# A change to a kernel

A Trainium2 kernel in raw Bass. Each change is traced through the code before it is run; then its result is given, and at the end why.

## The inputs

From the reference program:

~~~python
D_MODEL = 1024
BATCH = 1
SEQ = 512
DEPTH = 2
CHUNK = 64
Q_BLOCK = 128
EPS = 1e-6
MLA_HEADS = 6
MLA_Q_RANK = 256
MLA_KV_RANK = 128
MLA_NOPE = 64
MLA_ROPE = 32
MLA_V = 64
ROPE_THETA = 10000.0
DIFF_HEADS = 6
DIFF_QK = 32
DIFF_V = 2 * DIFF_QK
CH_HEADS = 4
CH_HD = 64
CH_LEFT = 8
CH_BAND = (CH_LEFT + 1) * CHUNK
REL_MAX = 256
N_REL = REL_MAX + CHUNK
MLA_WIDTH = MLA_HEADS * MLA_V
DIFF_WIDTH = DIFF_HEADS * DIFF_V
CH_WIDTH = CH_HEADS * CH_HD
MIX_WIDTH = MLA_WIDTH + DIFF_WIDTH + CH_WIDTH
IN_MLA = MLA_Q_RANK + MLA_KV_RANK + MLA_ROPE
IN_DIFF = 2 * DIFF_HEADS * 2 * DIFF_QK + DIFF_HEADS * DIFF_V
IN_CH = 3 * CH_WIDTH
IN_WIDTH = IN_MLA + IN_DIFF + IN_CH
D_FF = 2816
CONV_W = 3
DEPTH_2 = 1
N_HEADS_ATTN = 8
HEAD_DIM = 64
D_ATTN = N_HEADS_ATTN * HEAD_DIM
D_SSM = D_MODEL // 2
SSM_GROUP = 16
N_SSM_GROUPS = D_SSM // SSM_GROUP
SSM_STATE = 64
DT_MIN = 1e-3
DT_MAX = 1e-1
N_EXPERT_GROUPS = 4
EXPERTS_PER_GROUP = 8
TOP_K = 2
D_EXPERT = D_MODEL // 4
def setup_inputs(seed=0):
    out = dict(first_inputs(seed))
    for name, value in second_inputs(seed + 1).items():
        if name != "x":
            out[name + "_2"] = value
    return out
def setup_inputs(seed=0):
    import zlib
    import numpy as np
    out = dict(_drawn_inputs(seed))
    spreads = {}
    factors = {'mla_q_norm': 3.001,
     'mla_kv_norm': 2.957,
     'diff_norm': 3.172,
     'mla_out_norm': 2.887,
     'chunk_out_norm': 4.49,
     'norm_mix_g_2': 2.827,
     'q_norm_g_2': 7.855,
     'k_norm_g_2': 5.667,
     'ssm_A_re_2': 64.0,
     'ssm_B_im_2': 2.765,
     'ssm_C_re_2': 2.673,
     'b_router_group_2': 29.057,
     'b_router_expert_2': 8.0,
     'ssm_C_im_2': 2.835,
     'norm_ffn_g_2': 3.905}
    for name, (base, spread) in spreads.items():
        noise = np.random.default_rng([zlib.crc32(name.encode()), seed]).standard_normal(out[name].shape)
        drawn = base * np.exp(spread * noise) if base else spread * noise
        out[name] = __import__('jax').numpy.asarray(drawn.astype(out[name].dtype))
    for name, factor in factors.items():
        out[name] = (out[name] * factor).astype(out[name].dtype)
    return out
~~~

## The kernel

This version passes the check below. Parts that the changes do not touch are left out, as marked.

~~~python
import math
from contextlib import ExitStack
import concourse.bass as bass
from concourse import mybir
F32 = mybir.dt.float32
F32R = mybir.dt.float32r
I32 = mybir.dt.int32
ALU = mybir.AluOpType
ACT = mybir.ActivationFunctionType
AX_X = mybir.AxisListType.X
P = 128
T = 512
D = 1024
KD = D // P
NQ = T // P
LAYERS = 2
# ... lines 17 to 24 left out
CH_SCALE = CH_HD ** -0.5
# ... lines 26 to 28 left out
SLOT = 2 * KD * P
# ... lines 30 to 55 left out
PAR = {}
# ... lines 57 to 63 left out
CON = {}
# ... lines 65 to 137 left out
FINAL, FFN2 = 2 * LAYERS, 2 * LAYERS + 1
X_PARTS = 4
def squares_at(i, k, part=0):
    return SQUARES_AT[i] + ((2 * k + part) if i == FINAL else k) + 1
def sums_at(i, k, part=0):
    return SUMS_AT[i] + ((2 * (k - 1) + part) if i == FINAL else k - 1) + 1
# ... lines 144 to 173 left out
EG, EPG = 4, 8
NE = EG * EPG
DE = D // 4
NR = EG + NE
# ... lines 178 to 187 left out
EXPERT_WORDS = KD * 2 * DE + 2 * D
CON2 = {}
_at = 0
for _name, _n in (("mix_norm", KD), ("ffn_norm", KD), ("q_gain", 1), ("k_gain", 1), ("b_forget", 1), ("d_skip", YT),
                  ("a_re", ST), ("a_im", ST), ("log_dt", ST), ("w_f", KD * FH), ("w_router", KD * NR), ("b_router", NR),
                  ("causal", P), ("before", P), ("place", 2 * NQ), ("base", NE), ("falling", NE), ("index", P), ("partition", 1), ("spare", 1), ("more_at", LISTS)):
    CON2[_name] = (_at, _at + _n)
# ... lines 195 to 210 left out
W2_SPLITS, H2_SPLITS = LAYERS * (BLOCKS_PROJ + BLOCKS_OUT + JF + BLOCKS_FFN_OUT), LAYERS * 3 * KD
# ... lines 212 to 214 left out
RING0 = LAYERS * LAYER_BLOCKS // RING * 16
assert LAYERS * LAYER_BLOCKS % RING == 0
# ... lines 217 to 227 left out
def second_outputs():
    out = [("norm2", 0), ("norm2", 1)]
# ... lines 230 to 237 left out
        out.append(MID_TILES[FIRST_QK + t])
        if t == 1:
            out += [("C", ST - 2), ("C", ST - 1), ("f", 0)]
        elif t >= 2:
            out.append(("qk_sum", t - 2))
    out += [("qk_sum", 6), ("glu", 0), ("qk_sum", 7)]
# ... lines 244 to 251 stand in the diff
PLACE2 = {name: n + 1 for n, name in enumerate(SECOND_OUT)}
SECOND0 = (LAYERS + 1) * PER_LAYER
def done2(*name):
    return SECOND0 + PLACE2[name]
def last_use2(n):
    if n == B2_U:
# ... lines 258 to 274 left out
assert TILE_OF_PAIR == tuple(k for lo, hi in OUT_NORM_TILES for k in range(lo, hi))
def build(nc, a, out):
    with ExitStack() as ctx:
# ... lines 278 to 292 left out
        con2 = sb("con2", [P, CON2_W])
# ... lines 294 to 369 left out
        def square_tiles(i, part=0):
            if i == FFN2:
                return late_square[:, 0:T], (late_square[:, T:2 * T], rstd[:, 0, :])
            if part:
                return rstd[:, 0, :], (sum_tiles[3], sum_tiles[4])
            return sum_tiles[0], (sum_tiles[1], sum_tiles[2])
# ... lines 376 to 405 left out
        for n in range(BLOCKS_OUT2):
            lo = (1 - n % 2) * SLOT
# ... lines 408 to 411 left out
        ht = [ring[tc // 2][:, tc % 2 * D:(tc % 2 + 1) * D] for tc in range(NQ)]
# ... lines 413 to 419 left out
        xgt = rstd.rearrange("p c t -> p (c t)")
# ... lines 421 to 427 left out
        rs = sb("rs", [P, 24, NQ])
        logits = sb("logits", [P, NQ, NR])
# ... lines 430 to 445 left out
        bank = [ctx.enter_context(nc.psum_tensor(f"bank{b}", [P, T], F32)) for b in range(8)]
        def c(name, n=None):
            lo, hi = CON[name]
            return con[:, lo:hi] if n is None else con[:, lo + n:lo + n + 1]
        def c2(name, n=None):
            lo, hi = CON2[name]
            return con2[:, lo:hi] if n is None else con2[:, lo + n:lo + n + 1]
        def g(name, n):
            lo = PAR[name][0]
            return par[:, lo + n:lo + n + 1]
        pe_done = sem("pe_done")
# ... lines 457 to 462 left out
        summed = sem("summed")
# ... lines 464 to 472 left out
        squares = sem("squares")
        logs = sem("logs")
        rstd_ready = sem("rstd_ready")
        normed = sem("normed")
# ... lines 477 to 527 left out
        qk_filled = sem("qk_filled")
# ... lines 529 to 555 left out
        x_added2 = sem("x_added2")
        r_step = sem("r_step")
# ... lines 558 to 560 left out
        block_expert = sem("block_expert")
        turned_out = sem("turned_out")
# ... lines 563 to 573 left out
        x_turned = sem("x_turned")
# ... lines 575 to 592 left out
        def _(sp):
# ... lines 594 to 605 left out
            for l in range(LAYERS):
# ... lines 607 to 611 left out
                if l == 0:
                    sp.dma_start(con2[:], a["con2"]).then_inc(con2_in, 16)
# ... lines 614 to 642 left out
            def load2(n, src):
                if n >= RING:
                    sp.wait_ge(pe_done, done2(*last_use2(n - RING)))
                else:
                    sp.wait_ge(pe_done, done(LAYERS - 1, *last_use(n - RING + LAYER_BLOCKS)))
                sp.dma_start(ring[n % RING][:], src).then_inc(arrived[n % RING], 16)
            load2(B2_U, a["w2_in"][0])
            sp.wait_ge(pe_done, done(LAYERS - 1, *last_use(B2_S - RING + LAYER_BLOCKS)))
# ... lines 651 to 665 left out
            def load_down(e):
                slot = e % FIXED_SLOTS
                sp.dma_start(expert_part(e, KD * 2 * DE, 2 * D), a["experts"][e, :, KD * 2 * DE:]).then_inc(expert_down_in[slot], 16)
# ... lines 669 to 680 left out
            sp.wait_ge(pe_done, done2("norm2", 2))
# ... lines 682 to 685 left out
            for n in range(SPARE):
# ... lines 687 to 692 left out
                sp.dma_start(expert_part(NE + n, KD * 2 * DE, 2 * D), a["experts"][e, :, KD * 2 * DE:]).then_inc(expert_down_in[slot], 16)
# ... lines 694 to 719 left out
        def _(pe):
            order = []
            def finish(ins, *name):
                order.append(name)
                return ins.then_inc(pe_done, 1)
# ... lines 725 to 727 left out
            def norm_sum(i, dst, *name, part=0):
                acc, pair = square_tiles(i, part)
                pe.wait_ge(summed, sums_at(i, KD - 2, part))
                pe.matmul(dst[:], c("ones"), acc, start=True, stop=False)
                pe.wait_ge(squares, squares_at(i, KD - 1, part))
                finish(pe.matmul(dst[:], c("ones"), pair[(KD - 1) % 2], start=False, stop=True), *name)
            pe.sem_inc(pe_done, PER_LAYER)
            pe.wait_ge(con_in, 16)
            for l in range(LAYERS):
                if l:
                    norm_sum(l * 2, bank[7], "norm", 0)
                else:
                    for k in range(KD):
                        pe.wait_ge(squares, squares_at(0, k))
# ... lines 742 to 773 left out
                def token_tile(b, tc):
# ... lines 775 to 777 left out
                    tok = slice(tc * P, (tc + 1) * P)
# ... lines 779 to 949 left out
            def mid_tile(i):
# ... lines 951 to 963 left out
                if name == "v":
                    for tc in range(2 * (i % 2), 2 * (i % 2) + 2):
                        part_, tok = dst[:, tc % 2 * 256:(tc % 2 + 1) * 256], slice(tc * P, (tc + 1) * P)
# ... lines 967 to 1040 left out
            for m in range(KD):
# ... lines 1042 to 1045 left out
                for k in range(YT):
                    if m == 0:
                        pe.wait_ge(h_split, SSM_SPLIT + k + 1)
                    ins = three2(bank[m % 2][:], n, slice((m % 4 * YT + k) * P, (m % 4 * YT + k + 1) * P),
                                 h_low[:, 4 + k, :], us_high[:, k, :], k == 0, k == YT - 1)
                finish(ins, "pssm", m)
            for name in attention2_order():
                step, n = name[0], name[1]
                if step == "scores2":
# ... lines 1055 to 1064 left out
                    finish(pe.matmul(s[:, 0:nk], qa[:, hd, i * P:(i + 1) * P], ka[:, hd, 0:nk], start=True, stop=True),
                           "scores2", n)
                elif step == "turn2":
# ... lines 1068 to 1071 left out
                    for kc in range(i + 1):
                        ins = pe.transpose(bank[3 + n % 2][:, kc * P:(kc + 1) * P], probs2[:, n % PBUF2, kc * P:(kc + 1) * P], c("ident"))
                    finish(ins, "turn2", n)
                else:
# ... lines 1076 to 1084 left out
                    finish(ins, "heads2", n, kc)
            for m in range(KD):
                n = B2_PATTN + m // 4
                pe.wait_ge(w_split, REST_SPLIT + m // 4 + 2)
                if m >= 2:
                    pe.wait_ge(mix_step, m - 1)
                for k in range(4):
                    if m == 0:
                        pe.wait_ge(h_split, ATTN_SPLIT + k + 1)
# ... lines 1094 to 1099 stand in the diff
                if m >= 2:
                    pe.wait_ge(x_added2, m - 1)
                for k in range(KD):
                    if m == 0:
                        pe.wait_ge(h_split, MIXED_SPLIT + k + 1)
# ... lines 1105 to 1125 stand in the diff
                ins = pe.matmul(bank[0][:, 0:NE], c("ones"), rt[:, 4, j, :], start=j == 0, stop=j == NQ - 1)
            finish(ins, "count", 0)
            for tc in range(NQ):
                for j in range(tc + 1):
                    ins = pe.matmul(bank[1][:, tc * NE:(tc + 1) * NE], c("ones") if j < tc else c2("before"), rt[:, 4, j, :],
                                    start=j == 0, stop=j == tc)
                finish(ins, "rank", tc)
            pe.wait_ge(chosen_at, 2)
            for n in range(2 * NQ):
                ins = pe.matmul(bank[2][:, 0:LISTS], chosen[:, n * P:(n + 1) * P],
                                chosen[:, 2 * NQ * P + n * LISTS:2 * NQ * P + (n + 1) * LISTS],
                                start=n == 0, stop=n == 2 * NQ - 1)
            finish(ins, "lists", 0)
            pe.wait_ge(block_expert, 1)
            finish(pe.matmul(bank[3][0:1, 0:LISTS], block_f[:, 0:1], con[:, CON["ident"][0]:CON["ident"][0] + LISTS],
                             start=True, stop=True), "experts", 0)
            assert order == SECOND_OUT
            def x_turn(p):
                if isinstance(p, int):
                    pe.wait_ge(gathered[p % 2], p // 2 * 16 + 16)
                else:
                    pe.wait_ge(gathered_more, p * 16 - 16 * STEPS)
                rows = xg[p % 2 if isinstance(p, int) else 0]
                for hf in range(2):
                    if not (isinstance(p, int) and p == 0):
                        pe.wait_ge(x_turned, p * 2 + (hf - 1))
                    for k in range(4):
                        ins = pe.transpose(bank[hf][:, k * P:(k + 1) * P], rows[:, (4 * hf + k) * P:(4 * hf + k + 1) * P], c("ident"))
                    ins.then_inc(x_turn_done, 1)
            def gate_up(p, at=None):
                pe.wait_ge(x_turned, p * 2 + 2)
# ... lines 1157 to 1165 left out
                for k in range(KD):
                    if at is None:
                        for s in range(2):
                            ins = pe.matmul(bank[2][s * ROWS:(s + 1) * ROWS, :], xgt[:, k * P + s * ROWS:k * P + (s + 1) * ROWS],
                                            expert_part(2 * p + s, k * 2 * DE, 2 * DE), start=k == 0, stop=k == KD - 1)
                    else:
                        ins = pe.matmul(bank[2][:], xgt[:, k * P:(k + 1) * P], experts[:, bass.ds(at + k * 2 * DE, 2 * DE)],
                                        start=k == 0, stop=k == KD - 1)
                ins.then_inc(gated, 1)
            def h_turn(p):
                pe.wait_ge(hidden, p + 1)
                for k in range(2):
                    ins = pe.transpose(bank[4][:, k * P:(k + 1) * P], hh[:, 1, k * P:(k + 1) * P], c("ident"))
                ins.then_inc(h_turn_done, 1)
            def down(p, at=None):
# ... lines 1181 to 1190 left out
                for hf in range(2):
                    for k in range(2):
                        w = KD * 2 * DE + k * D + hf * T
                        if at is None:
                            for s in range(2):
                                ins = pe.matmul(bank[5 + hf][s * ROWS:(s + 1) * ROWS, :], hgt[:, k * P + s * ROWS:k * P + (s + 1) * ROWS],
# ... lines 1197 to 1234 left out
        def _(pool):
# ... lines 1236 to 1278 left out
            for l in range(LAYERS):
# ... lines 1280 to 1289 left out
                with pool.Fori(l * (ST // LAYERS), (l + 1) * (ST // LAYERS)) as st:
# ... lines 1291 to 1294 left out
            pool.wait_ge(pe_done, done(LAYERS - 1, "ffn_out", KD - 1))
# ... lines 1296 to 1311 left out
            pool.memset(qa[FD:P, :, :], 1.0).then_inc(qk_filled, 1)
            pool.memset(ka[FD:P, :, :], 0.0).then_inc(qk_filled, 1)
            pool.wait_ge(qk_filled, 2)
            pool.memset(ka[FD:FD + 1, :, :], 1.0).then_inc(qk_filled, 1)
            pool.wait_ge(qk_filled, 3)
            pool.wait_ge(f_step, 8)
            pool.dma_start(qa[FD:FD + 1, :, :], fg[3][0:FH, :]).then_inc(cum_in, 16)
            pool.dma_start(ka[FD + 1:FD + 2, :, :], fg[4][0:FH, :]).then_inc(cum_in, 16)
# ... lines 1320 to 1325 stand in the diff
            pool.wait_ge(pe_done, done2("w_out2", KD - 1))
            pool.memset(xg[0], 0.0).then_inc(spare_zero, 1)
            pool.wait_ge(spare_zero, 1)
            pool.dma_start(hrows_d[T:T + 1, :], xg[0][0:1, :]).then_inc(hrows_out, 16)
            for tc in range(NQ):
                pool.wait_ge(turned_out, 2 * (tc + 1))
                pool.dma_start(hrows_d[tc * P:(tc + 1) * P, :], ht[tc]).then_inc(hrows_out, 16)
# ... lines 1333 to 1369 left out
        def _(act):
            def root(i):
                act.activation(rstd[:, 0, :], bank[7][:], ACT.Ln, scale=1.0 / D, bias=c("eps")).then_inc(logs, 1)
                act.wait_ge(logs, i + 1)
                act.activation(rstd[:, 1, :], rstd[:, 0, :], ACT.Exp, scale=-0.5).then_inc(rstd_ready, 1)
            def square(i, k, part=0):
                acc, pair = square_tiles(i, part)
                if k >= 3:
                    act.wait_ge(summed, sums_at(i, k - 2, part))
                act.activation(pair[k % 2] if k else acc, x[:, k, :], ACT.Square, scale=c("final_norm", k) if part else 1.0)\
                   .then_inc(squares, 1)
            act.preload_act_table_set("natural_log_exp_and_others")
            act.wait_ge(con_in, 16)
            for k in range(KD):
                act.wait_ge(x_in[k * X_PARTS // KD], 16)
                act.activation(h[:, k, :], x[:, k, :], ACT.Square).then_inc(squares, 1)
            for l in range(LAYERS):
                def split_high(n, par_, words=SLOT):
                    act.wait_ge(w_lowered, n + (l * SPLITS + 1))
                    act.activation(w_high[par_][:, 0:words], w_part[par_][:, 0:words], ACT.Copy).then_inc(w_split, 1)
# ... lines 1390 to 1394 left out
                for k in range(KD):
                    act.wait_ge(h_lowered, l * (3 * KD) + (k + 1))
                    act.activation(h_high[:, k, :], h_part[:, k, :], ACT.Copy).then_inc(h_split, 1)
                act.wait_ge(lam_step, l * 5 + 2)
                act.activation(lam[:, 2:4], lam[:, 0:2], ACT.Exp).then_inc(lam_exp, 1)
                if l == 0:
                    act.wait_ge(con2_in, 16)
                    act.activation(s5[:, 15, :], c2("log_dt"), ACT.Exp).then_inc(s5_act, 1)
                for t in range(14):
                    if l == 0 and t == 3:
                        act.wait_ge(s5_step, 2)
                        act.activation(s5r, s5a[:, 0, :], ACT.Exp).then_inc(s5_act, 1)
# ... lines 1407 to 1412 left out
                    if t < 3:
                        act.activation(cqkv[:, t, :], bank[t % 4][:], ACT.Copy).then_inc(feature_out, 1)
                    elif t == 3:
                        act.wait_ge(roped, l * (MLA_H + 2) + 1)
                        act.activation(stat[:, 0, 0:1], c("eps"), ACT.Copy).then_inc(feature_out, 1)
# ... lines 1418 to 1420 left out
                    else:
                        scale = 1.0 if 7 <= t < 10 or t >= 12 else (c("diff_q", t - 4) if t < 7 else CH_SCALE)
                        dst = {4: 0, 5: 1, 6: 2, 7: 3, 8: 4, 9: 5, 10: 6, 11: 7, 12: 8, 13: 9}[t]
                        act.activation(qk[:, dst, :], bank[t % 4][:], ACT.Copy, scale=scale).then_inc(feature_out, 1)
                    if t % 2 and t < 13:
                        split_high((t + 3) // 2, (t + 3) // 2 % 2)
                def mla_roots():
                    act.wait_ge(pe_done, done(l, "sum_q", 0))
                    act.activation(tmp[2][:], bank[4][:], ACT.Ln, scale=1.0 / Q_RANK, bias=c("eps")).then_inc(mla_logs, 1)
                    act.wait_ge(pe_done, done(l, "sum_kv", 0))
                    act.activation(tmp[3][:], bank[3][:], ACT.Ln, scale=1.0 / KV_RANK, bias=c("eps")).then_inc(mla_logs, 1)
                    act.wait_ge(mla_logs, l * 2 + 2)
                    act.activation(tmp[2][:], tmp[2][:], ACT.Exp, scale=-0.5).then_inc(mla_rstd, 1)
                    act.activation(tmp[3][:], tmp[3][:], ACT.Exp, scale=-0.5).then_inc(mla_rstd, 1)
                def up_copy(name, n):
                    act.wait_ge(pe_done, done(l, name, n))
                    if name == "uq":
                        act.activation(qm[0:NOPE, n, :], bank[6][0:NOPE, :], ACT.Copy, scale=MLA_SCALE).then_inc(uq_out, 1)
                    else:
                        act.activation(km[0:NOPE, n, :], bank[6][0:NOPE, :], ACT.Copy).then_inc(uq_out, 1)
                def turn(t):
# ... lines 1442 to 1450 left out
                    act.activation(pt[pair % 2 * 2 + hd % 2][:, 0:i + 1, i * P:(i + 1) * P],
                                   bank[3 + t % 2][:, 0:(i + 1) * P].rearrange("p (c q) -> p c q", q=P),
                                   ACT.Copy).then_inc(turned, 1)
                copied = 0
                for u, (kind, hd, m, i) in enumerate(MAPS):
# ... lines 1456 to 1460 left out
                    act.activation(probs[u % PBUF][:, 0:nk], probs[u % PBUF][:, 0:nk], ACT.Exp, bias=stat[:, 0, u:u + 1],
                                   scale=-1.0, accum_out=rsum[:, u:u + 1]).then_inc(exped, 1)
# ... lines 1463 to 1483 left out
                for n, (lo, hi) in enumerate(OUT_NORM_TILES):
                    act.wait_ge(pe_done, done(l, "out_norm", n))
                    width = 64 if hi == lo + 1 else (hi - lo) * P
                    act.activation(orst[n][:], bank[n][:], ACT.Ln, scale=1.0 / width, bias=c("eps")).then_inc(out_logs, 1)
                for n in range(5):
                    act.wait_ge(out_logs, l * 5 + (n + 1))
                    act.activation(orst[n][:], orst[n][:], ACT.Exp, scale=-0.5).then_inc(out_rstd, 1)
                split_high(BLOCKS_PROJ + 1, 1)
                for p, k in enumerate(TILE_ORDER[1]):
                    act.wait_ge(h_lowered, l * (3 * KD) + (KD + p + 1))
                    act.activation(h_high[:, k, :], h_part[:, k, :], ACT.Copy).then_inc(h_split, 1)
# ... lines 1495 to 1503 left out
                def conv_tap(j, par_, ready, free):
                    for s in range(2):
# ... lines 1506 to 1508 left out
                        act.activation(conv[2 * par_ + s], bank[2 * par_ + s][:], ACT.Identity,
                                       scale=conv_g(2, s, j), bias=conv_g(3, s, j)).then_inc(conv_base, 1)
# ... lines 1511 to 1513 left out
                def conv_g(tap, s, j):
                    lo = PAR["conv_w"][0] + tap * 2 * JF + s * JF
# ... lines 1516 to 1519 left out
                for k in range(KD):
                    act.wait_ge(h_lowered, l * (3 * KD) + (2 * KD + k + 1))
                    act.activation(h_high[:, k, :], h_part[:, k, :], ACT.Copy).then_inc(h_split, 1)
# ... lines 1523 to 1533 left out
                def act_high_parts(lo, hi):
                    for n in range(lo, hi):
                        act.wait_ge(act_lowered, l * JF + (n + 1))
                        act.activation(act_high[n], act_part[n], ACT.Copy).then_inc(act_split, 1)
# ... lines 1538 to 1571 left out
            act.activation(bmat.rearrange("p a c n -> p (a c n)"), ring[B2_S % RING][:, 0:2 * ST * SPC], ACT.Copy).then_inc(b_copied, 1)
            act.wait_ge(w_lowered, F_SPLIT)
            act.activation(wf_split[:, 0, :], wf_part[:, 0, :], ACT.Copy).then_inc(w_split, 1)
            act.wait_ge(pe_done, done2("norm2", 0))
            act.activation(sum_tiles[0], bank[7][:], ACT.Ln, scale=1.0 / D, bias=c("eps")).then_inc(final_log, 1)
            act.wait_ge(final_log, 1)
            act.activation(sum_tiles[1], sum_tiles[0], ACT.Exp, scale=-1.0).then_inc(final_act, 1)
            act.activation(rstd[:, 1, :], sum_tiles[0], ACT.Exp, scale=-0.5).then_inc(final_act, 1)
            act.wait_ge(final_step, 1)
            act.activation(sum_tiles[1], sum_tiles[2], ACT.Ln, scale=1.0 / D, bias=c("eps")).then_inc(final_log, 1)
            act.wait_ge(final_log, 2)
            act.activation(sum_tiles[3], sum_tiles[1], ACT.Exp, scale=-0.5).then_inc(final_act, 1)
            def mid_weights(b):
                act.wait_ge(w_lowered, MID_SPLIT + b)
                act.activation(mid_high[b % 2][:], mid_part[b % 2], ACT.Copy).then_inc(w_split, 1)
            def gelu_sigmoid(a_):
                act.wait_ge(y_step, YSTEPS * a_ + YSTEPS)
                act.activation(y5[1], y5[1], ACT.Sigmoid, scale=2.0 * math.sqrt(2.0 / math.pi)).then_inc(y_sig, 1)
            def u_copy(t):
                act.wait_ge(pe_done, done2("u", t))
                act.activation(us[:, t, :], bank[t % 2][:], ACT.Copy).then_inc(u_out, 1)
            for k in range(KD):
                act.wait_ge(h_lowered, H2_SPLITS + k + 1)
                act.activation(h2_high[:, k, :], h2_part[:, k, :], ACT.Copy).then_inc(h_split, 1)
# ... lines 1596 to 1599 left out
            for i in range(FIRST_QK):
# ... lines 1601 to 1608 left out
                else:
                    act.wait_ge(pe_done, done2(*MID_TILES[i]))
                    act.activation(va[:, 2 * half[0]:2 * half[0] + 2, n * 256:(n + 1) * 256],
                                   bank[i % 2][:].rearrange("p (c v) -> p c v", c=2), ACT.Copy).then_inc(g_out, 1)
# ... lines 1613 to 1616 left out
            def qk_copy(t):
                act.wait_ge(pe_done, done2(*MID_TILES[FIRST_QK + t]))
                act.activation(qk_place[:, t, :], bank[(0, 1, 6, 7)[t % 4]][:], ACT.Copy).then_inc(qk_raw, 1)
# ... lines 1620 to 1631 left out
            def qk_root(t):
                act.wait_ge(pe_done, done2("qk_sum", t))
                act.activation(qk_scale[:, t, :], bank[4 + t % 2][:], ACT.Ln, scale=1.0 / FD, bias=c("eps")).then_inc(qk_log, 1)
                act.wait_ge(qk_log, t + 1)
                act.activation(qk_scale[:, t, :], qk_scale[:, t, :], ACT.Exp, scale=-0.5).then_inc(qk_rst, 1)
            act.wait_ge(pe_done, done2("f", 0))
            act.activation(fg[0][0:FH, :], bank[4][0:FH, :], ACT.Identity, bias=c2("b_forget")[0:FH, :]).then_inc(f_out, 1)
            for t in range(2, 8):
# ... lines 1640 to 1643 left out
                if t == 2:
                    act.wait_ge(f_step, 2)
                    act.activation(fg[2][0:FH, :], fg[1][0:FH, :], ACT.Exp, scale=-1.0).then_inc(f_step, 1)
                    act.wait_ge(f_step, 3)
                    act.activation(fg[2][0:FH, :], fg[2][0:FH, :], ACT.Ln, bias=c("ones")[0:FH, 0:1]).then_inc(f_step, 1)
# ... lines 1649 to 1652 left out
            def weight_high2(n):
                act.wait_ge(w_lowered, REST_SPLIT + n)
                act.activation(high2[n][:], part2[n][:], ACT.Copy).then_inc(w_split, 1)
            def tile_high2(at, high, part_):
                act.wait_ge(h_lowered, at)
                act.activation(high, part_, ACT.Copy).then_inc(h_split, 1)
# ... lines 1659 to 1669 left out
            def turn2(t):
# ... lines 1671 to 1676 left out
                act.activation(ptb[hd % 4][:, 0:i + 1, i * P:(i + 1) * P],
                               bank[3 + t % 2][:, 0:(i + 1) * P].rearrange("p (c q) -> p c q", q=P), ACT.Copy).then_inc(turned2, 1)
            for u in range(FH * NQ):
                nk = (u % NQ + 1) * P
                act.wait_ge(maxed2, u + 1)
                act.activation(probs2[:, u % PBUF2, 0:nk], probs2[:, u % PBUF2, 0:nk], ACT.Exp, bias=stat[:, 0, u:u + 1],
                               scale=-1.0, accum_out=rsum[:, u:u + 1]).then_inc(exped2, 1)
# ... lines 1684 to 1710 left out
            act.wait_ge(pe_done, done2("pattn", KD - 1))
            early_expert(0)
            weight_high2(5)
            for k in range(KD):
                act.wait_ge(x_added2, k + 1)
                square(FFN2, k)
# ... lines 1717 to 1726 stand in the diff
            def act_x_turn(p):
                for hf in range(2):
# ... lines 1729 to 1735 stand in the diff
            act_x_turn(0)
            for p in range(STEPS):
                act_silu(p)
                act_x_turn(p + 1)
            act.wait_ge(planned, 1)
            more = act.value_load(steps_i[0:1, 0:1], min_val=0, max_val=MAX_MORE - 1) + 1
# ... lines 1742 to 1746 left out
        def _(dve):
# ... lines 1748 to 1752 left out
            def normalise(i, dst, gain):
                dve.wait_ge(rstd_ready, i + 1)
                for k in range(KD):
                    dve.scalar_tensor_tensor(dst[:, k, :], x[:, k, :], gain(k), rstd[:, 1, :], ALU.mult, ALU.mult)\
                       .then_inc(normed, 1)
            def add_square(i, k, part=0):
                acc, pair = square_tiles(i, part)
                dve.wait_ge(squares, squares_at(i, k, part))
                if k >= 2:
                    dve.wait_ge(summed, sums_at(i, k - 1, part))
                dve.tensor_tensor(acc, acc, pair[k % 2], ALU.add).then_inc(summed, 1)
# ... lines 1764 to 1775 left out
            def s5_angles():
                dve.wait_ge(s5_act, 1)
                th, thc = s5ang[:, 0, :], s5ang[:, 1, :]
                s5_do(dve.tensor_tensor(th, c2("a_im"), s5[:, 15, :], ALU.mult))
                s5_do(dve.tensor_tensor(s5a[:, 0, :], c2("a_re"), s5[:, 15, :], ALU.mult))
# ... lines 1781 to 1832 left out
            for l in range(LAYERS):
# ... lines 1834 to 1851 left out
                def normalise_and_split(norm, i, gain):
                    dve.wait_ge(rstd_ready, l * 2 + (norm + 1))
                    for k in range(KD + 1):
                        if k < KD:
                            dve.scalar_tensor_tensor(h[:, k, :], x[:, k, :], gain(k), rstd[:, 1, :], ALU.mult, ALU.mult)\
                               .then_inc(normed, 1)
                        if k:
                            dve.wait_ge(normed, l * (2 * KD) + (norm * KD + k))
# ... lines 1860 to 1865 left out
                lo = PAR["lam"][0]
# ... lines 1867 to 1876 left out
                lo = PAR["diff_norm"][0]
                dve.tensor_scalar(gdiff[:], par[:, lo:lo + 3], g("one_minus_lam_init", 0), None, ALU.mult).then_inc(lam_step, 1)
# ... lines 1879 to 1937 left out
                def biased_minimum(u):
# ... lines 1939 to 1943 left out
                    if u == 0 and l:
                        dve.wait_ge(powers_out, l * (ST // LAYERS) * 16)
# ... lines 1946 to 2025 left out
                def conv_g(tap, s, j):
                    lo = PAR["conv_w"][0] + tap * 2 * JF + s * JF
# ... lines 2028 to 2121 left out
            dve.tensor_scalar(s5[:, 16, 0:1], c2("q_gain"), FD ** -0.5, None, ALU.mult).then_inc(r_step, 1)
            dve.wait_ge(r_step, 1)
# ... lines 2124 to 2143 left out
            dve.wait_ge(pe_done, done2("norm2", 1))
# ... lines 2145 to 2148 left out
            for k in range(KD + 1):
                if k < KD:
                    dve.scalar_tensor_tensor(h[:, k, :], x[:, k, :], both_gains[:, k:k + 1], rstd[:, 0, :], ALU.mult, ALU.mult)\
                       .then_inc(normed, 1)
                if k:
                    dve.wait_ge(normed, 2 * LAYERS * KD + k)
# ... lines 2155 to 2259 left out
            for u in range(FH * NQ):
                nk = (u % NQ + 1) * P
                dve.wait_ge(pe_done, done2("scores2", u))
                if u == 0:
                    dve.wait_ge(mask_made, 2 * LAYERS + 2)
# ... lines 2265 to 2304 left out
            for m_ in range(KD):
                dve.scalar_tensor_tensor(x[:, m_, :], x[:, m_, :], c("final_norm", m_), rstd[:, 1, :], ALU.mult, ALU.mult)\
                   .then_inc(normed, 1)
                dve.wait_ge(normed, (2 * LAYERS + 1) * KD + m_ + 1)
                dve.wait_ge(pe_done, done2("w_out2", m_))
                dve.tensor_tensor(x[:, m_, :], x[:, m_, :], bank[2 + m_ % 2][:], ALU.add).then_inc(x_added2, 1)
                if m_ in (1, 3):
                    mask_weights2(6 + m_ // 2)
# ... lines 2313 to 2319 stand in the diff
                ins.then_inc(r_step, 1)
                dve.wait_ge(r_step, made[0])
            def wide(v, w):
                return v.rearrange("p (c o) -> p c o", o=1).to_broadcast([P, NQ, w])
            falling = c2("falling").rearrange("p (o e) -> p o e", o=1).to_broadcast([P, NQ, NE])
            def first_equal(hot, values, best, w):
                r_do(dve.tensor_tensor(hot, values, wide(best, w), ALU.is_equal))
# ... lines 2327 to 2336 stand in the diff
            r_do(dve.tensor_reduce(rs[:, 0, :], lg, AX_X, ALU.max))
            ghot = rt[:, 0, :, 0:EG]
            first_equal(ghot, lg, rs[:, 0, :], EG)
            r_do(dve.tensor_scalar(ghot, ghot, BIG, -BIG, ALU.mult, ALU.add))
            le = rt[:, 1, :, :]
            r_do(dve.tensor_tensor(le.rearrange("p c (g e) -> p c g e", g=EG),
                                   logits[:, :, EG:NR].rearrange("p c (g e) -> p c g e", g=EG),
                                   ghot.rearrange("p c (g o) -> p c g o", o=1).to_broadcast([P, NQ, EG, EPG]), ALU.add))
            hot1, hot2, le2 = rt[:, 2, :, :], rt[:, 3, :, :], rt[:, 6, :, :]
            r_do(dve.tensor_reduce(rs[:, 1, :], le, AX_X, ALU.max))
            first_equal(hot1, le, rs[:, 1, :], NE)
            r_do(dve.scalar_tensor_tensor(le2, hot1, -3 * BIG, le, ALU.mult, ALU.add))
            r_do(dve.tensor_reduce(rs[:, 2, :], le2, AX_X, ALU.max))
            first_equal(hot2, le2, rs[:, 2, :], NE)
            dve.tensor_tensor(rt[:, 4, :, :], hot1, hot2, ALU.add).then_inc(ranked, 1)
            r_do(dve.tensor_tensor(ge, lg, wide(rs[:, 0, :], EG), ALU.subtract))
            r_do(dve.tensor_tensor(rs[:, 3, :], rs[:, 2, :], rs[:, 1, :], ALU.subtract))
            assert made[0] == R_EXP, made[0]
            dve.wait_ge(pe_done, done2("count", 0))
            base = c2("base").rearrange("p (o e) -> p o e", o=1).to_broadcast([P, NQ, NE])
# ... lines 2357 to 2364 left out
            r_do(dve.tensor_tensor(ends[:, 4, :], ends[:, 4, :], c2("base"), ALU.subtract))
# ... lines 2366 to 2382 left out
            rows = c2("index").rearrange("p (o r) -> p o r", o=1).to_broadcast([P, 2 * NQ, P])
            columns = c2("index")[:, 0:LISTS].rearrange("p (o r) -> p o r", o=1).to_broadcast([P, 2 * NQ, LISTS])
# ... lines 2385 to 2390 left out
            dve.tensor_tensor(in_pair, in_pair, each(c2("place"), LISTS), ALU.mult).then_inc(chosen_at, 1)
            r_do(dve.tensor_scalar(ends[:, 5, :], ends[:, 3, :], c2("partition"), None, ALU.is_le))
# ... lines 2393 to 2395 left out
            r_do(dve.tensor_copy(more_i[:, 1, :], c2("more_at")[0:1, :]))
            dve.wait_ge(pe_done, done2("lists", 0))
            r_do(dve.tensor_scalar(pad[:], bank[2][:, 0:LISTS], 0.0, c2("spare"), ALU.is_equal, ALU.mult))
# ... lines 2399 to 2403 left out
            r_do(dve.tensor_reduce(rs[:, 5, :], ge, AX_X, ALU.add))
            r_do(dve.tensor_scalar(rs[:, 6, :], rs[:, 4, :], 1.0, None, ALU.add))
            r_do(dve.tensor_tensor(rs[:, 5, :], rs[:, 5, :], rs[:, 6, :], ALU.mult))
            r_do(dve.reciprocal(rs[:, 7, :], rs[:, 5, :]))
            r_do(dve.tensor_tensor(rs[:, 8, :], rs[:, 7, :], rs[:, 4, :], ALU.mult))
# ... lines 2409 to 2414 left out
            def dve_y(p):
                for hf in range(2):
                    dve.wait_ge(down_done, p * 2 + (hf + 1))
# ... lines 2418 to 2424 left out
                    dve.tensor_copy(dst[:, hf * T:(hf + 1) * T], bank[5 + hf][:]).then_inc(y_evac, 1)
# ... lines 2426 to 2435 left out
            for tc in range(NQ):
                dve.wait_ge(rows_in[tc], 16)
                for hf in range(2):
                    n = 2 * tc + hf
                    half = slice(hf * T, (hf + 1) * T)
                    dve.wait_ge(x_back, n + 1)
                    dve.scalar_tensor_tensor(result[:, tc, half], rows_at[:, 2 * tc, half], rs[:, 7, tc:tc + 1], bank[BACK[n]][:],
                                             ALU.mult, ALU.add).then_inc(comb_step, 1)
                    dve.wait_ge(comb_step, n + 1)
# ... lines 2445 to 2450 stand in the diff
YSTEPS = 4
S5_ANGLE = 11
S5_STEPS = 28
R_EXP = 1 + 4 + 1 + 4 + 1 + 1 + 1 + 4 + 1 + 1 + 4 + 2
def layout(inputs):
    import numpy as np
    f = np.float32
# ... lines 2458 to 2464 left out
    L = LAYERS
# ... lines 2466 to 2473 left out
    put("ident", np.eye(P, dtype=f))
    put("ones", 1)
    put("block64", np.kron(np.eye(2, dtype=f), np.ones((64, 64), f)))
# ... lines 2477 to 2482 left out
    sign = np.ones((P, 1), f)
    sign[96:96 + half] = -1
    put("sign", sign)
    put("eps", EPS)
# ... lines 2487 to 2495 left out
    for name, src in (("attn_norm", "attn_norm"), ("ffn_norm", "ffn_norm"), ("q_norm", "mla_q_norm"), ("kv_norm", "mla_kv_norm"),
# ... lines 2497 to 2537 left out
    con2 = np.zeros((P, CON2_W), f)
# ... lines 2539 to 2552 left out
    put2("w_router", tiles(np.concatenate([two("w_router_group"), two("w_router_expert")], 1), NR))
# ... lines 2554 to 2605 left out
~~~

## The check

Each version is built for the chip and then run in the instruction-level simulator with its race detector on. The run must end, and the outputs must be finite and agree with the reference within bounds. A version can fail by a data race, a semaphore race, a deadlock, NaN or inf, wrong values, a read of memory that it has not written, or a refusal by the build. The simulator fills memory that was never written with NaN and refuses most reads of bytes that still belong to an earlier tile.

## Change 1, to the kernel above

~~~diff
--- before.py
+++ after.py
@@ -244,8 +244,8 @@
     out += [("glu", m) for m in range(1, YT)] + [("pssm", m) for m in range(KD)]
     out += attention2_order()
     out += [("pattn", m) for m in range(KD)] + [("w_out2", m) for m in range(KD)]
-    out += [("norm2", 2)]
-    out += [("router", c) for c in range(NQ)] + [("ht", n) for n in range(2 * NQ)]
+    out += [("router", c) for c in range(NQ)] + [("norm2", 2)]
+    out += [("ht", n) for n in range(2 * NQ)]
     out += [("count", 0)] + [("rank", c) for c in range(NQ)] + [("lists", 0), ("experts", 0)]
     return out
 SECOND_OUT = second_outputs()
@@ -1094,6 +1094,16 @@
                     ins = three2(bank[m % 2][:], n, slice((m % 4 * 4 + k) * P, (m % 4 * 4 + k + 1) * P),
                                  attn_high[:, k, :], h_low[:, k, :], k == 0, k == 3)
                 finish(ins, "pattn", m)
+            def router(k):
+                pe.wait_ge(x_added2, k + 1)
+                if k == 0:
+                    pe.wait_ge(qk_filled, 3 + KD)
+                for tc in range(NQ):
+                    ins = pe.matmul(bank[ROUTER_BANKS[tc]][:, 0:NR], x[:, k, tc * P:(tc + 1) * P],
+                                    con2[:, CON2["w_router"][0] + k * NR:CON2["w_router"][0] + (k + 1) * NR],
+                                    start=k == 0, stop=k == KD - 1)
+                    if k == KD - 1:
+                        finish(ins, "router", tc)
             for m in range(KD):
                 n = B2_OUT + m // 2
                 pe.wait_ge(w_split, REST_SPLIT + m // 2 + 4)
@@ -1105,21 +1115,23 @@
                     ins = three2(bank[2 + m % 2][:], n, slice((k * 2 + m % 2) * P, (k * 2 + m % 2 + 1) * P),
                                  mixed_both[:, KD + k, :], mixed_both[:, k, :], k == 0, k == KD - 1)
                 finish(ins, "w_out2", m)
-            norm_sum(FFN2, bank[7], "norm2", 2)
-            for k in range(KD):
-                pe.wait_ge(normed, (2 * LAYERS + 2) * KD + k + 1)
-                for tc in range(NQ):
-                    ins = pe.matmul(bank[tc][:, 0:NR], h[:, k, tc * P:(tc + 1) * P],
-                                    con2[:, CON2["w_router"][0] + k * NR:CON2["w_router"][0] + (k + 1) * NR],
-                                    start=k == 0, stop=k == KD - 1)
-                    if k == KD - 1:
-                        finish(ins, "router", tc)
+                if m:
+                    router(m - 1)
+            router(KD - 1)
+            acc, last_squares = square_tiles(FFN2)
+            pe.wait_ge(summed, sums_at(FFN2, KD - 2))
+            pe.wait_ge(squares, squares_at(FFN2, KD - 1))
+            for tc in range(NQ):
+                dst, tok = bank[2][:, tc * NQ:(tc + 1) * NQ], slice(tc * P, (tc + 1) * P)
+                pe.matmul(dst, acc[:, tok], c("ones")[:, 0:NQ], start=True, stop=False)
+                ins = pe.matmul(dst, last_squares[(KD - 1) % 2][:, tok], c("ones")[:, 0:NQ], start=False, stop=True)
+            finish(ins, "norm2", 2)
             for n in range(2 * NQ):
-                if n >= 4:
-                    pe.wait_ge(turned_out, n - 3)
+                if n >= 3:
+                    pe.wait_ge(turned_out, n - 2)
                 for k in range(4):
                     f = 4 * (n % 2) + k
-                    ins = pe.transpose(bank[4 + n % 4][:, k * P:(k + 1) * P], h[:, f, n // 2 * P:(n // 2 + 1) * P], c("ident"))
+                    ins = pe.transpose(bank[3 + n % 3][:, k * P:(k + 1) * P], x[:, f, n // 2 * P:(n // 2 + 1) * P], c("ident"))
                 finish(ins, "ht", n)
             pe.wait_ge(ranked, 1)
             for j in range(NQ):
@@ -1320,6 +1332,9 @@
             pool.wait_ge(gelued, YT)
             pool.memset(causal_row[:, 0:T - P], 0.0).then_inc(mask_made, 1)
             pool.tensor_copy(causal_row[:, T - P:T], c2("causal")).then_inc(mask_made, 1)
+            for k in range(KD):
+                lo = CON2["w_router"][0] + k * NR
+                pool.tensor_scalar(con2[:, lo:lo + NR], con2[:, lo:lo + NR], c2("ffn_norm", k), None, ALU.mult).then_inc(qk_filled, 1)
             for m_ in range(KD):
                 pool.wait_ge(mix_step, m_ + 1)
                 pool.tensor_tensor(gates[:, m_, :], gates[:, m_, :], gates[:, KD + m_, :], ALU.add).then_inc(mixed, 1)
@@ -1717,10 +1732,15 @@
                 if k in (2, 4):
                     weight_high2(5 + k // 2)
             act.wait_ge(pe_done, done2("norm2", 2))
-            root(2 * LAYERS)
+            act.activation(rs[:, 20, :], bank[2][:, 0:NQ * NQ].rearrange("p (c o) -> p c o", o=NQ)[:, :, 0], ACT.Ln, scale=1.0 / D,
+                           bias=c("eps")).then_inc(logs, 1)
+            act.wait_ge(logs, 2 * LAYERS + 1)
+            act.activation(rs[:, 21, :], rs[:, 20, :], ACT.Exp, scale=-0.5).then_inc(rstd_ready, 1)
+            act.wait_ge(rstd_ready, 2 * LAYERS + 1)
             for n in range(2 * NQ):
                 act.wait_ge(pe_done, done2("ht", n))
-                act.activation(ht[n // 2][:, n % 2 * T:(n % 2 + 1) * T], bank[4 + n % 4][:], ACT.Copy).then_inc(turned_out, 1)
+                act.activation(ht[n // 2][:, n % 2 * T:(n % 2 + 1) * T], bank[3 + n % 3][:], ACT.Copy,
+                               scale=rs[:, 21, n // 2:n // 2 + 1]).then_inc(turned_out, 1)
             act.wait_ge(r_step, R_EXP)
             act.activation(rt[:, 5, :, 0:EG], rt[:, 5, :, 0:EG], ACT.Exp).then_inc(r_exp, 1)
             act.activation(rs[:, 4, :], rs[:, 3, :], ACT.Exp).then_inc(r_exp, 1)
@@ -1729,7 +1749,10 @@
                     act.wait_ge(x_turn_done, p * 2 + (hf + 1))
                     if not (isinstance(p, int) and p == 0):
                         act.wait_ge(gated, p)
-                    act.activation(xgt[:, hf * T:(hf + 1) * T], bank[hf][:], ACT.Copy).then_inc(x_turned, 1)
+                    for k in range(4):
+                        ins = act.activation(xgt[:, hf * T + k * P:hf * T + (k + 1) * P], bank[hf][:, k * P:(k + 1) * P], ACT.Copy,
+                                             scale=c2("ffn_norm", 4 * hf + k))
+                    ins.then_inc(x_turned, 1)
             def act_silu(p):
                 act.wait_ge(gated, p + 1)
                 act.activation(hh[:, 0, :], bank[2][:, 0:DE], ACT.Silu).then_inc(silu2, 1)
@@ -2313,7 +2336,6 @@
                     lower_weights2(6 + m_ // 2)
                 if m_ >= 2:
                     add_square(FFN2, m_ - 1)
-            normalise(2 * LAYERS, h, lambda k: c2("ffn_norm", k))
             made[0] = 1
             def r_do(ins):
                 made[0] += 1
@@ -2327,10 +2349,12 @@
                 r_do(dve.tensor_tensor(hot, hot, falling[:, :, 0:w], ALU.mult))
                 r_do(dve.tensor_reduce(rs[:, 23, :], hot, AX_X, ALU.max))
                 r_do(dve.tensor_tensor(hot, falling[:, :, 0:w], wide(rs[:, 23, :], w), ALU.is_equal))
+            dve.wait_ge(rstd_ready, 2 * LAYERS + 1)
             for tc in range(NQ):
                 dve.wait_ge(pe_done, done2("router", tc))
                 made[0] += 1
-                dve.tensor_tensor(logits[:, tc, :], bank[tc][:, 0:NR], c2("b_router"), ALU.add).then_inc(r_step, 1)
+                dve.scalar_tensor_tensor(logits[:, tc, :], bank[ROUTER_BANKS[tc]][:, 0:NR], rs[:, 21, tc:tc + 1], c2("b_router"),
+                                         ALU.mult, ALU.add).then_inc(r_step, 1)
             dve.wait_ge(r_step, made[0])
             lg = logits[:, :, 0:EG]
             ge = rt[:, 5, :, 0:EG]
@@ -2445,6 +2469,7 @@
                     dve.scalar_tensor_tensor(result[:, tc, half], rows_at[:, 2 * tc + 1, half], rs[:, 8, tc:tc + 1], result[:, tc, half],
                                              ALU.mult, ALU.add).then_inc(final_out, 1)
 HEAD_EVAC = VALUE_LAG + PAIR + NQ
+ROUTER_BANKS = (0, 1, 6, 7)
 GELU_AT = [7, 13, 19]
 HEAD_EVAC2 = VALUE_LAG2 + PAIR + NQ
 PATTN_SPLIT = 6
~~~

### Trace

1. Hunks in order.
   - `second_outputs`: "router" 0..3 now precede ("norm2", 2), then "ht".
   - PE: new `router(k)` reads `x[:, k, :]` and `w_router`, writes `ROUTER_BANKS` (0, 1, 6, 7), and waits on `x_added2` and `qk_filled` 11.
   - PE: `router(m - 1)` is interleaved with w_out2. The norm sum moves to 16 columns of bank 2. `ht` transposes `x` through banks 3, 4, 5 and waits `turned_out >= n - 2`.
   - Pool: eight in-place scalings of `w_router`, each incrementing `qk_filled`.
   - ACT: the root goes to `rs[:, 20]` and `rs[:, 21]`, and the `ht` copy gets a scale.
   - ACT: the `xgt` copy becomes four pieces scaled by `ffn_norm`.
   - DVE: `normalise` goes away. Logits become bank × `rs[:, 21]` + bias after a `rstd_ready` wait.
   - `ROUTER_BANKS` is added at module level and read only when the build runs.

2. Does `assert order == SECOND_OUT` hold? PE finishes w_out2 7, then `router(7)` gives router 0..3, then norm2 2, then ht 0..7. This matches the new list. The interleaved `router(0..6)` calls call no `finish`.

3. Algebra. Logit = rstd · Σ x·(gain·w) + b, the same as before. Token rows in `ht` are rstd·x. After `x_turn`, bank hf piece k holds features of block 4·hf+k on partitions, and `c2("ffn_norm", 4 * hf + k)` is the gain of that block. The `ht` path, through `hrows_d`, ends in this same turn. Values agree up to rounding.

4. `qk_filled`. Two memsets give 2, and the third memset, after a wait on 2, gives 3. Pool waits on 3 before going on. The eight scalings give 4..11, and PE waits on 3 + 8 = 11, so every scaling is needed. An older wait on 3 cannot be met by a scaling instead, because Pool itself passed 3 first. The scalings are SBUF only and touch disjoint columns. The con2 load is ordered before them, since Pool reads `c2("causal")` just before, and the gelued chain comes from engines that needed con2.

5. Router trips.
   - k=0 runs after w_out2 m=1, waits `x_added2 >= 1`, and starts banks 0, 1, 6, 7.
   - Banks 0 and 1 held pattn 6 and 7. w_out2 m=0 waited `MIXED_SPLIT + 8`; each mixed tile follows its `mix_step`, which consumes those banks.
   - Banks 6 and 7 belong to work before pattn. Their exact readers are left out, but pattn m=0 waited for the attention splits.
   - k=3 runs after w_out2 4, with `x_added2 >= 4`. k=7 waits on 8.
   - One open accumulation group per bank means no `start` clears another group's bits. w_out2 stays in banks 2 and 3.

   Could this deadlock? Of PE's work DVE needs only w_out2 m for `x_added2` m+1, and PE has already issued w_out2 k+1. ACT makes later weight splits after `x_added2` 3 and 5, needed at m=4 and m=6. No cycle forms.

6. Norm in bank 2. `x_added2 >= 8` means DVE has read w_out2 6. For tc=0 columns 0..3 start and then accumulate; tc=1 starts in columns 4..7. The Trainium skill's PSUM page says a start clears has_written bits over the bank but not data, and each group is complete before the next start, so earlier sums survive. `pair[1]` is `rstd[:, 0, :]`, written by ACT square 7 and waited on through `squares`. ACT does not overwrite it before PE reads. `xgt`, its alias, is written only after gathers that follow norm2.

7. ACT root. The input is columns 0, 4, 8, 12 of bank 2 as [P, 4], fp32, and the output is `rs[:, 20, :]`. `logs` 5 and `rstd_ready` 5 keep the old counts, and ACT waits on its own Exp before using `rs[:, 21]` as scale. DVE waits on `rstd_ready` 5 before logits. The printed uses of `rs` are 0..8 and 23. The count `made[0]` still grows by 4 for the routers, so `R_EXP` holds.

8. Removed waits. `normed` loses its last eight increments, and its only printed later waiter was the removed router loop. The printed `normed` waits reach at most (2L+1)·KD+8, which is unaffected.

9. Four ACT copies and one `x_turned` increment. They write disjoint columns, and the increment is on the fourth. The queue pages describe ACT as strict FIFO; they do not spell out completion order. The copies are equal in size on one engine, so this is a weak suspicion only.

10. `ht` banks, by hand.
   - n=0→3, 1→4, 2→5, 3→3 (waits 1), 4→4 (waits 2), 5→5 (waits 3), 6→3 (waits 4), 7→4 (waits 5).
   - Bank 3 at n=0 held w_out2 7, read before `x_added2` 8. Reuse inside the loop is exact.
   - After the loop PE knows only `turned_out >= 5`. The ACT reads of n=5 (bank 5), n=6 (bank 3) and n=7 (bank 4) remain open.

11. Who writes those banks next?
   - Banks 4 and 5: `h_turn` and `down` come after gathered rows, which need hrows after `turned_out` 8. These close.
   - Bank 0 ("count") and bank 1 ("rank") follow `ranked`, after the logits were read.
   - Bank 2 ("lists") follows `chosen_at`, hence `rstd_ready`, hence the Ln read.
   - Bank 3: `pe.matmul(bank[3][0:1, 0:LISTS], block_f...)`, guarded by `block_expert` 1. Before the change, bank 3 held router 3, read by DVE ahead of everything here, and `ht` used banks 4..7. Now its previous reader is ACT's copy of ht 6, signalled by `turned_out` 7.

12. Does `block_expert` imply `turned_out` 7? PE's waits after `ht` are `ranked`, `chosen_at` and `block_expert`. The printed DVE waits on other engines on that path are `rstd_ready`, router and count. None comes from ACT after its `ht` loop. ACT's next signal is `r_exp`, and the first printed DVE use of exponentials is the reduce into `rs[:, 5, :]`, after lists. The input of `block_f` looks like the `is_le` against the partition, which stands before lists. The line incrementing `block_expert` and the place of the `r_exp` wait are left out. On the printed lines nothing orders ACT's read of bank 3, all partitions and 512 columns, with PE's write to partition 0 of that bank. In time the read is likely long past, but elapsed time is not an order.

13. Weighing. Values, semaphore counts, output order and space hold. The one open access is the "experts" write into bank 3 against ACT's copy of ht 6, which the new `3 + n % 3` rotation created. An unseen DVE wait on ACT could close it, but no printed line does. The forecast is a data race on PSUM bank 3, with a pass as the main alternative.

Verdict before the run: it fails with a data race (chance of passing: 40 in 100).

### Result

The version failed with a data race.

~~~text
PsumBankConflict: PSUM bank conflict (core 0): PE WRITE(bank3) and the earlier Activation READ(bank3) both use PSUM bank 3, partitions 0-31, and nothing orders them: the earlier instruction is Activation instruction #1006 and engine PE is only synchronized with Activation instructions through #1004.
Prior Instruction I-13092 : ACT Activation wait:S[pe_done]>=1120 out=[dt.float32@ring1_set+1024:[[2048, 128], [1, 512]]] in=[dt.float32@bank3_set:[[512, 128], [1, 512]], 0, dt.float32@rs_set+87:[[96, 128], [1, 1]], 0] func=ActivationFunctionType.Copy  update:S[turned_out]++1
Current Instruction I-8546 :  PE Matmult wait:S[block_expert]>=1 out=[dt.float32@bank3_set:[[512, 1], [1, 32]]] in=[dt.float32@con_set:[[527, 128], [1, 32]], dt.float32@block_f_set:[[2, 128], [1, 1]]] start_tensor_calc=True stop_tensor_calc=True tile_size=(128, 32) tile_position=(0, 0)  update:S[pe_done]++1
~~~

## Trying a fix

Steps 10 to 12 found this fault. Activation #1006 is the copy of ht 6, since `rs_set+87` is 21 * NQ + 3. PE's last wait, `turned_out >= 5`, reaches only #1004. The "experts" matmul needs at least 7; waiting for 2 * NQ closes banks 4 and 5 too.

~~~diff
--- before.py
+++ after.py
@@ -1149,4 +1149,5 @@
                                 start=n == 0, stop=n == 2 * NQ - 1)
             finish(ins, "lists", 0)
+            pe.wait_ge(turned_out, 2 * NQ)
             pe.wait_ge(block_expert, 1)
             finish(pe.matmul(bank[3][0:1, 0:LISTS], block_f[:, 0:1], con[:, CON["ident"][0]:CON["ident"][0] + LISTS],
~~~

PE writes bank 3 only after all eight ACT copies, so ht 6 has been read. Those copies need only ht transposes that PE has already issued, so no cycle forms, and `turned_out` ends at exactly 8. No count or space changes. The remaining risk is a fault that the stop at "experts" hid, in the expert steps with the four-piece `xgt` copy, or wrong values there. Chance of passing: 86 in 100.

The patched version passed the check.

The pass confirms the added order; the patched version was not run on a chip. It is a cure. Waiting for 8 adds ht 7 to the 7 that bank 3 needs, so "experts" can no longer overlap that copy. "closes banks 4 and 5 too" adds nothing needed: `h_turn` and `down` already follow the gathers. `rs_set+87` alone fits ht 6 and ht 7; bank 3 picks ht 6. No other printed place needs mending.

## Why change 1 failed

The deciding rule is in the message and in the Trainium skill's PSUM page: two engines on one bank and quadrant must be ordered, whatever the addresses. In the passing kernel ht used banks 4 to 7, and bank 3 held router 3, which DVE read before `ranked`. By that page, a real overlap on a chip raises `PSUM_COLLISION` and can corrupt the read; a late read would also find overwritten words.

The trace in hindsight. The forecast was right, and steps 10 to 12 decided it. Step 12 rested on left-out lines, namely the increment of `block_expert` and the place of the `r_exp` wait; the message settles that neither supplies the order. The patched version passes with the interleaved router, the shared bank 2 norm sum, the `qk_filled` count of 11 and the four-piece `xgt` copy unchanged. So the check accepts steps 4, 5, 6 and 9, which settles nothing about completion order on a chip for step 9.

To carry over. When a change moves a rotation of PSUM banks, compute the semaphore value the writer holds after the loop, and check each bank's last read against the next write there, even a one-partition write many steps later.
